# A change to a kernel

A Trainium2 kernel in raw Bass. Each change is traced through the code before it is run; then its result is given, and at the end why.

## The inputs

From the reference program:

~~~python
D_MODEL = 1024
BATCH = 1
SEQ = 128
DEPTH = 2
DEC_BATCH = 1
DEC_SEQ = 256
PAST_LEN = 128
GRID_W = 64
EPS = 1e-6
ATT_HEADS = 8
ATT_KV_HEADS = 2
HEAD_DIM = 64
ATT_GROUP = ATT_HEADS // ATT_KV_HEADS
ATT_W = ATT_HEADS * HEAD_DIM
KV_W = ATT_KV_HEADS * HEAD_DIM
ATT_COLS = ATT_W + 2 * KV_W
WINDOW = 128
BLK = 128
ROPE_BASE = 10000.0
RW_HEADS = 4
RW_HD = 64
RW_W = RW_HEADS * RW_HD
RW_W_RANK = 32
RW_A_RANK = 32
RW_G_RANK = 64
RW_COLS = 3 * RW_W + RW_W_RANK + RW_A_RANK + RW_G_RANK
RW_DECAY_SCALE = 0.606531
RW_GN_EPS = 64e-5
SSD_HEADS = 4
SSD_HD = 64
SSD_W = SSD_HEADS * SSD_HD
SSD_GROUPS = 2
SSD_STATE = 64
SSD_CONV_K = 3
SSD_CONV_DIM = SSD_W + 2 * SSD_GROUPS * SSD_STATE
SSD_CHUNK = 128
SSD_COLS = SSD_W + SSD_CONV_DIM + SSD_HEADS
IN_COLS = ATT_COLS + RW_COLS + SSD_COLS
MIX_W = ATT_W + RW_W + SSD_W
N_EXPERTS = 16
N_GROUPS = 4
EXP_PER_GROUP = N_EXPERTS // N_GROUPS
TOP_K = 2
D_FF = 256
MOE_BLK = 128
kernel_name = 'hybrid_diffusion_prefix_trunk_step'
~~~

The reference program's inputs, by name, type and shape:

~~~text
x_prompt: float32 [1, 128, 1024]
x_sample: float32 [1, 256, 1024]
cache_k: float32 [1, 2, 128, 2, 64]
cache_v: float32 [1, 2, 128, 2, 64]
state_rwkv: float32 [1, 2, 2, 4, 64, 64]
state_ssd: float32 [1, 2, 2, 4, 64, 64]
c: float32 [1, 1024]
c_ctx: float32 [1024]
w_mod: float32 [2, 1024, 6144]
b_mod: float32 [2, 6144]
norm1_w: float32 [2, 1024]
norm2_w: float32 [2, 1024]
w_in: float32 [2, 1024, 2436]
w_out: float32 [2, 1024, 1024]
q_norm_w: float32 [2, 64]
k_norm_w: float32 [2, 64]
attn_sink: float32 [2, 8]
rw_mu: float32 [2, 2, 896]
rw_w0: float32 [2, 2, 256]
rw_w_up: float32 [2, 2, 32, 256]
rw_a0: float32 [2, 2, 256]
rw_a_up: float32 [2, 2, 32, 256]
rw_g_up: float32 [2, 64, 256]
rw_k_k: float32 [2, 256]
rw_k_a: float32 [2, 256]
rw_r_k: float32 [2, 4, 64]
rw_ln_w: float32 [2, 256]
rw_ln_b: float32 [2, 256]
ssd_conv_w: float32 [2, 3, 512]
ssd_conv_b: float32 [2, 512]
ssd_dt_bias: float32 [2, 2, 4]
ssd_a_log: float32 [2, 2, 4]
ssd_d: float32 [2, 4]
ssd_norm_w: float32 [2, 256]
router_w: float32 [1024, 16]
router_bias: float32 [16]
exp_gate: float32 [2, 16, 1024, 256]
exp_up: float32 [2, 16, 1024, 256]
exp_down: float32 [2, 16, 256, 1024]
~~~

## The kernel

This version passes the check below. Parts that the changes do not touch are left out, as marked.

~~~python
import concourse.bass as bass
from concourse import mybir
from contextlib import ExitStack
DEPTH = 2
P = 128
D = 1024
KT = D // P
TILES = 3
COL = [0, P + 1, 2 * P + 1]
W = 3 * P + 1
LAT = COL[1]
TILE_COLUMNS = [(0, LAT), (LAT, COL[2]), (COL[2], W)]
# ... lines 13 to 40 left out
MOD_PLACES = ["start", "norm1", "sc0", "sc2", "pv1", "pv2", "rw", "rw2", "rw3", "ssd", "gate", "norm2", "rows", "held", "tail"]
MOD_AT = {(0, "start"): 1, (0, "norm1"): 3, (0, "sc0"): 1, (0, "sc2"): 1, (0, "pv1"): 1, (0, "pv2"): 1,
          (0, "rw"): 1, (0, "rw2"): 1, (0, "rw3"): 1, (0, "ssd"): 1, (0, "gate"): 1, (0, "norm2"): 1, (0, "tail"): 1,
          (1, "norm1"): 1, (1, "sc0"): 1, (1, "sc2"): 1, (1, "pv1"): 1, (1, "pv2"): 1, (1, "rw"): 1,
# ... lines 45 to 47 left out
def modulation_schedule():
    queue = [(l, c) for l in range(DEPTH) for c in range(MOD_CHUNKS)]
    out = {}
    for l in range(DEPTH):
        for place in MOD_PLACES:
            n = MOD_AT.get((l, place), 0)
# ... lines 54 to 57 left out
def modulation_steps(l, place):
    out, pending = [], []
    for at in [(m, x) for m in range(DEPTH) for x in MOD_PLACES]:
        steps = [("modT", *chunk) for chunk in pending]
        pending = []
        for chunk in MOD_SCHEDULE[at]:
            steps.append(("mod", *chunk))
            steps += [("modT", *x) for x in pending]
            pending = [chunk]
        if at[1] == "norm1":
            steps += [("modT", *x) for x in pending]
            pending = []
        if at == (l, place):
            out = steps
# ... lines 72 to 78 stand in the diff
def chunk_of(q, d):
    if q < CONTEXT_STEPS:
        return q if d == 0 else 1 - q
    return q if d == 0 else 7 - q
def batch_of(q, d):
    return RW_BATCHES.index((chunk_of(q, d) // 2, d))
def recurrence(q):
    out = [("values", q)]
    if q != 0:
# ... lines 88 to 114 stand in the diff
    out += [("ssd_ends", 0), ("factors", 4), ("factors", 5)] + recurrence(4)
    out += [("ssd_states", 0)]
    for step in recurrence(5):
        out.append(step)
        if step[0] == "carry":
            out.append(("fill", "rw3"))
    return out
RW_ORDER = rw_order()
SSD_STATES = [(0, 0), (0, 1), (1, 0), (2, 1)]
ATT_STEPS = [("scores", 0), ("scores", 1), ("values", 0), ("scores", 2), ("values", 1), ("values", 2)]
def key_tiles(t):
    return 3 if t else 1
def columns(names):
    at, out = 0, {}
# ... lines 129 to 137 left out
CONST_COLS, CONST_N = columns([
    ("head", 128), ("ident", 128), ("rot", 128),
    ("inv", 192), ("ident64", 64), ("rw0", 128), ("rw1", 128), ("nd0", 64), ("nd1", 64), ("before", 128),
# ... lines 141 to 150 left out
def psum_plan():
    plan = []
    def g(consumer, *key):
        plan.append((key, consumer))
    def fill(l, place):
        for step in modulation_steps(l, place):
            g("a" if step[0] == "mod" else "v", *step)
    for l in range(DEPTH):
# ... lines 159 to 164 left out
        for c in range(U_TILES):
            g("va"[c % 2], "u", l, c)
            for step in AFTER_U.get(c, ()):
# ... lines 168 to 187 left out
                    for i in range(5):
                        g("v", "rope", l, i)
        for step, t in ATT_STEPS:
            if step == "scores":
                for i in range(8 if t else 2):
                    g("a", "sc", l, t, i)
                if t != 1:
                    fill(l, f"sc{t}")
            else:
                for grp in range(2):
                    for b in range(key_tiles(t)):
                        g("va"[t == 2 and b % 2], "pT", l, t, grp, b)
                g("a", "pv", l, t)
# ... lines 201 to 210 stand in the diff
                k = int(step[-1])
                if k < 4:
                    g("v" if k == 3 else "a", "p", l, b + 1, k)
                    g("a", "p", l, b, k)
                if k > 1:
                    g("v", "t", l, b, k)
                    g("a", "t", l, b + 1, k)
            elif step == "transpose":
                for m in (b, b + 1):
                    g("a", "tT", l, m)
            elif step[:5] == "cross":
                for m in (b, b + 1):
                    g("v", "cross", l, m, int(step[-1]))
            elif step == "merge0":
# ... lines 225 to 228 left out
            elif step == "merge1":
# ... lines 230 to 250 left out
            elif step == "ssd_columns":
                g("a", "dtt", l)
            elif step == "ssd_rows":
                for d in range(2):
                    g("a", "cs", l, 4 * d + b)
            elif step == "ssd_tokens":
                g("a", "xt", l, b)
            elif step == "ssd_scores":
# ... lines 259 to 274 left out
        for half in range(2):
# ... lines 276 to 313 left out
        for step, b in HELD_STEPS:
# ... lines 315 to 345 left out
def homes_of(stream, plan):
    order_of = {key: n for n, (key, _) in enumerate(plan)}
    last, number = [None] * len(HOMES), [0] * len(HOMES)
    home, before, count, early = [], [], [], set()
# ... lines 350 to 381 left out
        last[i] = n
# ... lines 383 to 386 left out
        after = []
# ... lines 388 to 398 left out
    for l in range(DEPTH):
        first = [n for n in loads if stream[n][0][:2] == ("expert", l) and
                 (HOMES[home[n]][0] in ("sq", "hT", "ring") if before[n] is None else stream[before[n]][0][0] == "fixed")]
        at = sorted(loads.index(n) for n in first)
        assert at == list(range(at[0], at[0] + len(at)))
        loads[at[0]:at[0] + len(at)] = sorted(first, key=lambda n: (free_at(n), n))
# ... lines 405 to 410 left out
def program(nc, a):
# ... lines 412 to 416 left out
    with ctx:
        def sb(name, n):
            return ctx.enter_context(nc.sbuf_tensor("sb_" + name, [P, n], fp32))
        def sem(name):
            return ctx.enter_context(nc.semaphore(name))
        def shaped(ap, *dims):
            names = [f"d{i}" for i in range(len(dims))]
            sizes = {k: v for k, v in zip(names[1:], dims[1:])}
            return ap.rearrange(f"p ({' '.join(names)}) -> p {' '.join(names)}", **sizes)
# ... lines 426 to 445 left out
        AREN = 14390
# ... lines 447 to 472 left out
        rw = [arena, 0, AREN]
        kdir = carve(rw, 2, W)
        gate_rw = carve(rw, 2, W)
        bonus = carve(rw, 2, W)
        y_rw = carve(rw, 2, W)
        rv_tm = carve(rw, 2, TILES, P)
        S = [[carve(rw, 4, 64) for _ in range(2)] for _ in range(2)]
        S_kept = carve(rw, 4, 64)
        decay_half = carve(rw, 4, CHUNKS)
        half_total = carve(rw, 4, CHUNKS)
        decay_step = carve(rw, 4, CHUNKS)
        reuse = rw[1]
        qn = carve(rw, 5, W)
        csum = carve(rw, 4, W)
        sgw = carve(rw, 4, W)
        scratch = [arena, rw[1], AREN]
        asig = carve(rw, 4, W)
        mixed_k = carve(rw, 2, W)
        mixed_v = carve(rw, 2, W)
        mixed_lora = carve(rw, 1, W)
# ... lines 493 to 503 left out
        rw2 = [arena, reuse, AREN]
        tail = [u_flat, 0, 13 * (W + 2)]
        spare = [tmp, 0, 2 * W]
        g4 = [carve(rw2, 4, 4, 64) for _ in RW_BATCHES]
        at_o = [[o_flat, (4 + 2 * i) * W, (6 + 2 * i) * W] for i in range(2)]
        kb_tm = [carve(at_o[0], 4, P), carve(at_o[1], 4, P), carve(rw2, 4, P), carve(rw2, 4, P)]
# ... lines 510 to 516 left out
        power = [carve(tail, 2, 4, 64) for _ in range(2)]
        x_sol = carve(tail, 4, 64)
        inv = [carve(tail, 4, 64) for _ in range(2)]
        invT = [carve(tail, 4, 64) for _ in RW_BATCHES]
        cross = [carve(spare, 4, 64) for _ in range(2)]
# ... lines 522 to 530 left out
        ss = [arena, rw2[1], AREN]
# ... lines 532 to 571 left out
        def C(name, rows=slice(0, P)):
            lo, hi = CONST_COLS[name]
            return consts[rows, lo:hi]
# ... lines 575 to 580 left out
        def bc(ap, dim, n):
            ap = ap.unsqueeze(dim)
            shape = list(ap.shape)
            shape[dim] = n
            return ap.broadcast_to(shape)
# ... lines 586 to 594 left out
        psum_filled = sem("psum_filled")
# ... lines 596 to 606 left out
        def filled(eng, *key):
            eng.wait_ge(psum_filled, index[key] + 1)
            return banks[index[key] % 8]
        def read(*key):
            consumer = plan[index[key]][1]
            released[consumer] += 1
            assert read_no[key] == released[consumer], key
            return psum_read[consumer]
        def taken(eng, *key):
            eng.wait_ge(psum_read[plan[index[key]][1]], read_no[key])
# ... lines 617 to 623 left out
        def skip_reads(eng, consumer, l, b):
            first, end = block_groups(l, b)
            before = reads_before(consumer, first)
# ... lines 627 to 646 left out
        shifted_ready = sem("shifted_ready")
        probs_ready = sem("probs_ready")
        kv_copied = sem("kv_copied")
        lora_in_ready = sem("lora_in_ready")
        rw_values_ready = sem("rw_values_ready")
        lora_ready = sem("lora_ready")
        kk_sq_ready = sem("kk_sq_ready")
        kk_root_ready = sem("kk_root_ready")
        qk_root_ready = sem("qk_root_ready")
        gn_root_ready = sem("gn_root_ready")
        bonus_in_ready = sem("bonus_in_ready")
        decay_arg_ready = sem("decay_arg_ready")
        kb_exp_ready = sem("kb_exp_ready")
# ... lines 660 to 665 stand in the diff
        gn_in_ready = sem("gn_in_ready")
        gn_sq_ready = sem("gn_sq_ready")
        conv_ready = sem("conv_ready")
        silu_ready = sem("silu_ready")
        dt_parts = sem("dt_parts")
        cs_ready = sem("cs_ready")
        lat_decay_ready = sem("lat_decay_ready")
        le_arg_ready = sem("le_arg_ready")
        le_ready = sem("le_ready")
        xdd_ready = sem("xdd_ready")
        gated_sq_ready = sem("gated_sq_ready")
        z_ready = sem("z_ready")
        mix_ready = sem("mix_ready")
# ... lines 679 to 772 left out
        def _(pool):
            pool.wait_ge(zeros_set, 1)
            filled(pool, "u", 0, 3)
            pool.dma_start(x_slots.rearrange("(b p) c -> p b c", p=SLOT),
                           bc(o_flat[0:SLOT, 0:D], 1, BLOCKS)).then_inc(slots_cleared, 16)
            pool.dma_start(y_slots[STORED * SLOT:, :].rearrange("(b p) c -> p b c", p=SLOT),
                           bc(o_flat[0:SLOT, 0:D], 1, BLOCKS - STORED)).then_inc(slots_cleared, 16)
# ... lines 780 to 838 left out
        HALVES = (slice(0, 64), slice(64, P))
        @block.tensor
        def _(pe):
# ... lines 842 to 904 left out
            def in_projection(l):
                for c in range(U_TILES):
# ... lines 907 to 920 left out
                    for step in AFTER_U.get(c, ()):
# ... lines 922 to 970 left out
            def attention(l):
                def att_scores(t):
                    c0 = COL[t]
                    if t == 0:
                        banks_ = [open_bank(pe, "sc", l, 0, g) for g in range(2)]
                        pe.wait_ge(rope_ready, l + 1)
                        for m in range(4):
                            for g, side in enumerate(HALVES):
# ... lines 979 to 983 left out
                    for m in range(4):
                        banks_ = [open_bank(pe, "sc", l, t, 2 * m + g) for g in range(2)]
                        for swapped in ("", "_swapped"):
                            for g, side in enumerate(HALVES):
                                mm(banks_[g][:, band:band + P], C("ident" + swapped, side),
                                   C(f"ssd{2 - t}" + swapped, side), not swapped, False)
                        for g, side in enumerate(HALVES):
                            mm(banks_[g][:, 0:2 * P], qn[side, m, c0:c0 + P], qn[side, 4, LAT:W], False, False)
                        for g, side in enumerate(HALVES):
                            mm(banks_[g][:, 2 * P:3 * P], qn[side, m, c0:c0 + P], Lp("kc", side), False, True)\
                                .then_inc(psum_filled, 1)
                def att_values(t):
# ... lines 996 to 1008 left out
                    for b in range(key_tiles(t)):
                        for g, side in enumerate(HALVES):
# ... lines 1011 to 1028 left out
            def sixteen(banks_, at, lhsT, rhs, turned=(0, 1)):
                for j in range(4):
                    last = []
                    for m in range(2):
                        for i, q in enumerate(HALVES):
                            out = HALVES[(i + turned[m]) % 2]
                            ins = mm(banks_[m][out, at + 64 * j:at + 64 * j + 64], lhsT[m][q, j, :], rhs[m][q, j, :])
                        last.append(ins)
                return last
            def eight(bank, at, lhsT, rhs):
                for j in range(4):
                    for q in HALVES:
                        last = mm(bank[q, at + 64 * j:at + 64 * j + 64], lhsT[q, j, :], rhs[q, j, :])
                return last
# ... lines 1043 to 1049 stand in the diff
                else:
                    recurrence_step(l, step, b)
            def ssd_step(l, step, k):
                if step == "ssd_columns":
                    bank = open_bank(pe, "dtt", l)
                    pe.wait_ge(cs_ready, l + 1)
                    for t in range(TILES):
                        for i, src in ((0, dt_t), (1, cs)):
                            c = (2 * t + i) * DT_ROWS
                            last = tr(bank[:, c:c + DT_ROWS], src[0:DT_ROWS, COL[t]:COL[t] + P], DT_ROWS)
                    last.then_inc(psum_filled, 1)
                elif step == "ssd_rows":
                    banks_ = [open_bank(pe, "cs", l, 4 * d + k) for d in range(2)]
                    for d, bank in enumerate(banks_):
# ... lines 1064 to 1066 left out
                elif step == "ssd_tokens":
                    bank = open_bank(pe, "xt", l, k)
                    pe.wait_ge(silu_ready, l + 1)
                    for i in range(3):
                        last = tr(bank[:, i * P:(i + 1) * P], u[:, UX + i, 1 + COL[k]:1 + COL[k] + P])
                    last.then_inc(psum_filled, 1)
                elif step == "ssd_scores":
                    for g, p in enumerate(HALVES):
                        bank = open_bank(pe, "gt", l, k, g)
                        mm(bank[:, 0:P], u[p, UB, 1 + COL[k]:1 + COL[k] + P],
                           u[p, UC, 1 + COL[k]:1 + COL[k] + P]).then_inc(psum_filled, 1)
                elif step == "ssd_states":
                    bank = open_bank(pe, "hst", l)
                    pe.wait_ge(xdd_ready, l + 1)
                    for i, (t, d) in enumerate(SSD_STATES):
                        for g in range(2):
                            p = 64 * g
# ... lines 1084 to 1090 stand in the diff
                    for k in range(2):
                        for c, q in enumerate(HALVES):
                            c0 = COL[t] + CHUNK * c
                            for half, p in enumerate(HALVES):
                                at = (2 * i + k) * P
                                last = mm(banks_[half][q, at:at + P], kb[p, k, d, i, c0:c0 + CHUNK],
# ... lines 1097 to 1102 stand in the diff
                        c0 = COL[t] + CHUNK * c
                        for half, p in enumerate(HALVES):
                            last = mm(banks_[half][q, i * 64:i * 64 + 64], ar[p, d, i, 0, c0:c0 + CHUNK],
                                      kb[p, 1, d, i, c0:c0 + CHUNK])
                            if i and c:
                                last.then_inc(psum_filled, 1)
# ... lines 1109 to 1123 stand in the diff
                            taken(pe, "p", l, b, k - 1)
                        last = sixteen(banks_, 256, pw[::-1], pwT[::-1], (1, 0))
                        if k < 3:
                            last = sixteen(banks_, 0, pwT[::-1], pw[::-1], (1, 0))
                        for ins in last:
# ... lines 1129 to 1134 stand in the diff
                        else:
                            pe.wait_ge(powers_plus_one, len(RW_BATCHES) * l + b + k - 1)
                        if k > 2:
                            for m in pair:
                                taken(pe, "t", l, m, k - 1)
                        for ins in sixteen(banks_, 0, [pwT[0], pwT[1] if k == 4 else cross[1]], inv):
                            ins.then_inc(psum_filled, 1)
                elif step == "transpose":
                    banks_ = [open_bank(pe, "tT", l, m) for m in pair]
                    for m in pair:
                        taken(pe, "t", l, m, 4)
                    one = bc(C("ident64"), 1, 4)
                    for ins in sixteen(banks_, 0, inv, [one, one]):
                        ins.then_inc(psum_filled, 1)
                elif step[:5] == "cross":
                    k = int(step[-1])
                    banks_ = [open_bank(pe, "cross", l, m, k) for m in pair]
                    if k:
                        for m in pair:
                            taken(pe, "t", l, m, 5)
                    else:
                        pe.wait_ge(cross_left_ready, len(RW_BATCHES) * l + b + 2)
                    for ins in sixteen(banks_, 0, [g4[m][:, :, 2, :] for m in pair], inv):
                        ins.then_inc(psum_filled, 1)
                elif step == "merge0":
                    banks_ = [open_bank(pe, "t", l, m, 5) for m in pair]
                    taken(pe, "cross", l, b + 1, 0)
                    taken(pe, "tT", l, b + 1)
                    for ins in sixteen(banks_, 0, [invT[m] for m in pair], cross):
                        ins.then_inc(psum_filled, 1)
                    banks_ = [open_bank(pe, "tt", l, m, 0) for m in pair]
                    for m in range(2):
                        eight(banks_[m], 0, cross[m], invT[pair[m]]).then_inc(psum_filled, 1)
                elif step == "merge1":
                    banks_ = [open_bank(pe, "tt", l, m, 1) for m in pair]
                    taken(pe, "cross", l, b + 1, 1)
                    for m in pair:
                        taken(pe, "tt", l, m, 0)
                    for ins in sixteen(banks_, 0, cross, [invT[m] for m in pair]):
                        ins.then_inc(psum_filled, 1)
            def recurrence_step(l, step, q):
                if step == "factors":
                    b = q
                    t, d = RW_BATCHES[b]
                    c0 = COL[t]
                    bank = open_bank(pe, "kbt", l, b)
                    for i in range(2):
                        for k in range(2):
                            at = (2 * i + k) * P
                            last = tr(bank[:, at:at + P], kb[:, k, d, i, c0:c0 + P])
                    last.then_inc(psum_filled, 1)
                    return
                chain, old = int(q >= CONTEXT_STEPS), S[int(q >= CONTEXT_STEPS)][q % 2]
                chunks = [chunk_of(q, d) for d in range(2)]
                sides = [HALVES[c % 2] for c in chunks]
                starts = [COL[c // 2] + CHUNK * (c % 2) for c in chunks]
                tiles = [c // 2 for c in chunks]
                batches = [batch_of(q, d) for d in range(2)]
# ... lines 1193 to 1199 stand in the diff
                            last = mm(bank[side, 64 * j:64 * j + 64], g4[batches[d]][side, j, 0, :],
                                      rv_tm[side, j // 2, tiles[d], p])
                    last.then_inc(psum_filled, 1)
                elif step == "carry":
                    banks_ = [open_bank(pe, "rS", l, q, half) for half in range(2)]
                    if q == CONTEXT_STEPS:
                        pe.wait_ge(state_ready, l + 1)
                    else:
                        taken(pe, "st", l, q - 1, 1)
                    for i in range(2):
                        for d, side in enumerate(sides):
                            for half, p in enumerate(HALVES):
                                last = mm(banks_[half][side, i * 64:i * 64 + 64],
                                          ar[p, d, i, 0, starts[d]:starts[d] + CHUNK], old[p, 2 * d + i, :])
                                if i and d:
# ... lines 1215 to 1220 stand in the diff
                    rhs = r_rhs if q else r_values[0]
                    for j in range(4):
                        for d, side in enumerate(sides):
                            last = mm(bank[side, 64 * j:64 * j + 64], invT[batches[d]][side, j, :], rhs[side, j, :])
                    last.then_inc(psum_filled, 1)
                elif step == "state":
                    banks_ = [open_bank(pe, "st", l, q, d) for d in range(2)]
                    taken(pe, "kbt", l, batches[1])
                    for j in range(4):
                        for d, side in enumerate(sides):
                            i, p = j // 2, HALVES[j % 2]
                            mm(banks_[d][p, i * 64:i * 64 + 64], kb_tm[slot_of(batches[d])][side, 2 * i, p],
                               rv_tm[side, i, tiles[d], p], i == 0, False)
                    taken(pe, "x", l, q)
                    for j in range(4):
                        for d, side in enumerate(sides):
                            i, p = j // 2, HALVES[j % 2]
                            last = mm(banks_[d][p, i * 64:i * 64 + 64], kb_tm[slot_of(batches[d])][side, 2 * i + 1, p],
# ... lines 1239 to 1241 left out
                elif step == "output":
                    banks_ = [open_bank(pe, "y", l, q, d) for d in range(2)]
                    taken(pe, "x", l, q)
                    for k, left in ((1, None), (3, x_sol)):
                        for j in range(4):
                            for d, side in enumerate(sides):
                                i, p = j // 2, HALVES[j % 2]
                                lhsT = rv_tm[side, i, tiles[d], p] if left is None else left[side, j, :]
                                last = mm(banks_[d][p, i * 64:i * 64 + 64], lhsT, g4[batches[d]][side, j, k, :],
# ... lines 1251 to 1253 left out
                    if q:
                        bank = open_bank(pe, "yS", l, q)
                        for i in range(2):
                            for d in range(2):
                                for p in HALVES:
# ... lines 1259 to 1281 left out
            def ssd_output(l, t):
# ... lines 1283 to 1287 left out
                for d in range(2):
                    for g in range(2):
                        for hh, p in enumerate(HALVES):
# ... lines 1291 to 1296 left out
                for d in range(2):
                    src = shaped(Lp("sssd"), 4, 64) if t == 1 + d else h_mid
                    for g, hh in ((0, 0), (1, 1), (0, 1), (1, 0)):
                        q = HALVES[g]
                        last = mm(banks_[g][HALVES[hh], 0:P], src[q, 2 * d + hh, :],
# ... lines 1302 to 1324 left out
            def moe(l):
# ... lines 1326 to 1370 left out
                def transposed(b):
# ... lines 1372 to 1378 left out
                    for k in range(KT):
                        last = nc.tensor.transpose(bank[:, k * SLOT:(k + 1) * SLOT], tokens[:, k * P:(k + 1) * P],
                                                   C("ident64", half))
# ... lines 1382 to 1415 left out
                def add_held(banks_, t, blocks, gathered_too):
# ... lines 1417 to 1422 left out
                    for b in blocks:
                        taken(pe, "down", l, STORED + b)
                        for i in range(4):
                            for half, bank in zip(HALVES, banks_):
# ... lines 1427 to 1446 left out
                def more(b):
# ... lines 1448 to 1456 left out
                    with pe.Else():
                        first, end = block_groups(l, b)
                        pe.wait_ge(psum_filled, first)
                        for consumer in "av":
                            pe.wait_ge(psum_read[consumer], reads_before(consumer, first))
                        pe.nop().then_inc(psum_filled, end - first)
# ... lines 1463 to 1493 left out
        def _(act):
# ... lines 1495 to 1542 left out
            def shifts(before, first, segments):
                for k in range(KT):
                    act.wait_ge(h_scaled, before + k + 1)
                    for g, lo, hi in segments:
                        last = f(hT[:, k, lo:hi], hT[:, k, lo:hi], ACT.Identity,
                                 bias=mod[:, first + k, g:g + 1])
                    last.then_inc(h_ready, 1)
            def in_projection(l):
                for c in range(U_TILES):
# ... lines 1552 to 1565 left out
                    for step in AFTER_U.get(c, ()):
# ... lines 1567 to 1667 left out
            def rwkv_step(l, step, b):
# ... lines 1669 to 1676 left out
                if step == "ssd_columns":
# ... lines 1678 to 1680 left out
                elif step == "ssd_rows":
# ... lines 1682 to 1684 left out
                elif step == "ssd_carry":
                    taken(act, "cs", l, 7)
                    f(ce, le[:, :, LAT:W], ACT.Exp).then_inc(lat_decay_ready, 1)
                elif step == "ssd_tokens":
                    bank = filled(act, "xt", l, b)
                    f(x_tm[:, b, :], bank[:, 0:3 * P], ACT.Copy).then_inc(read("xt", l, b), 1)
                elif step == "ssd_decays":
                    act.wait_ge(le_arg_ready, 8 * l + 4 * (b + 1))
                    part = le[:, 4 * b:4 * b + 4, :]
                    f(part, part, ACT.Exp).then_inc(le_ready, 1)
                elif step[:5] == "power":
                    k = int(step[-1])
                    if k == 3:
                        filled(act, "t", l, b, 3)
                        bank = filled(act, "p", l, b, 3)
# ... lines 1700 to 1705 stand in the diff
                            elif k == 2:
                                act.wait_ge(powers_plus_one, len(RW_BATCHES) * l + b + 1)
                            copy(power[m].rearrange("p k j n -> p (k j) n"), "p", l, b + m, k)
                    if k > 1:
                        copy(inv[1], "t", l, b + 1, k)
                elif step == "transpose":
                    for m in (b, b + 1):
                        copy(invT[m], "tT", l, m)
                elif step == "merge0":
                    copy(inv[1], "t", l, b + 1, 5)
                    copy(invT[b + 1], "tt", l, b + 1, 0)
                elif step == "merge1":
                    copy(invT[b + 1], "tt", l, b + 1, 1)
# ... lines 1719 to 1816 left out
        def _(dve):
# ... lines 1818 to 1823 left out
            def tt(out, x, y, op):
                return v.tensor_tensor(out, x, y, op)
# ... lines 1826 to 1843 left out
            def fill(l, place):
                for kind, ml, c in modulation_steps(l, place):
# ... lines 1846 to 1849 left out
                    bm = bc(C(f"bmod{ml}")[:, 4 * c:4 * c + 4], 2, 2)
                    tt(out, shaped(bank[:, 0:P], 4, 32)[:, :, 0:2], bm, ALU.add).then_inc(read("modT", ml, c), 1)
                    for scale, name, last_chunk in ((scale1, "n1", 3), (scale2, "n2", 9)):
                        if c == last_chunk:
                            taken(dve, "modT", ml, c)
                            sc = mod[:, 4 * c - 4:4 * c + 4, :]
                            link(stt(scale, sc, 1.0, bc(C(f"{name}_{ml}"), 2, 2), ALU.add, ALU.mult))
# ... lines 1857 to 1875 left out
            def attention(l):
# ... lines 1877 to 1896 left out
                def probabilities(t):
# ... lines 1898 to 1900 left out
                    for i in range(0, 8, 4):
# ... lines 1902 to 1913 left out
                        tt(out, bc(bc(C("ident"), 1, 2), 1, 2), bc(shaped(total, 2, 2), 3, P), ALU.mult)\
# ... lines 1915 to 1959 left out
            def decay_sums(l):
# ... lines 1961 to 1968 left out
                for t in range(TILES):
                    part = csum[:, :, COL[t]:COL[t] + P].rearrange("p k (c n) -> p k c n", n=CHUNK)
                    last = tt(part, part, bc(half_total[:, :, 2 * t:2 * t + 2], 3, CHUNK), ALU.add)
# ... lines 1972 to 2005 left out
                last.then_inc(factors_ready, 1)
            def first_states(l):
                latent = shaped(Lp("srw"), 4, 64)
                for d in range(2):
                    k = slice(2 * d, 2 * d + 2)
                    c = chunk_of(CONTEXT_STEPS, d)
                    last = tt(S[1][0][:, k, :], latent[:, k, :], bc(decay_half[:, k, c], 2, 64), ALU.mult)
                last.then_inc(state_ready, 1)
                tt(decay_step[:, 0:2, 0:5], decay_half[:, 0:2, 0:5], decay_half[:, 0:2, 1:6], ALU.mult)
                last = tt(decay_step[:, 2:4, 1:6], decay_half[:, 2:4, 1:6], decay_half[:, 2:4, 0:5], ALU.mult)
                link(last)
                v.tensor_copy(decay_step[:, 0:2, 1], decay_half[:, 0:2, 1])
                link(v.tensor_copy(decay_step[:, 2:4, 0], decay_half[:, 2:4, 0]))
# ... lines 2019 to 2025 stand in the diff
                else:
                    recurrence_step(l, step, b)
            def ssd_step(l, step, k):
                if step == "ssd_args":
                    d, row = k // 4, 32 * (k // 4) + k % 4
                    dve.wait_ge(lat_decay_ready, l + 1)
                    taken(dve, "dtt", l)
                    for t in range(TILES):
                        part = le[:, k, COL[t]:COL[t] + P]
                        last = stt(part, part, dtc[:, t, 1, row:row + 1], C(f"ssd{d}"), ALU.subtract, ALU.add)
                    last.then_inc(le_arg_ready, 1)
                elif step == "ssd_queries":
                    if k == 0:
# ... lines 2039 to 2045 left out
                    q, r = HALVES[g], 4 * d + 2 * g
                    tt(ce[q, r:r + 2, :], ce[q, r:r + 2, :], bc(u[q, UC, 1 + LAT:1 + W], 1, 2), ALU.mult)
                elif step == "ssd_values":
                    taken(dve, "xt", l, k)
                    xv = x_tm[:, k, 0:2 * P].rearrange("p (h c) -> p h c", h=4)
                    for d in range(2):
                        tt(xdt[:, k, d, :, :], xv, bc(dtc[:, k, 0, 32 * d:32 * d + 4], 2, 64), ALU.mult)
                elif step == "ssd_scores":
# ... lines 2054 to 2059 left out
                    for g in range(2):
                        bank = filled(dve, "gt", l, k, g)
                        for r in (2 * g, 4 + 2 * g):
                            x = le[:, r:r + 2, COL[k]:COL[k] + P]
                            last = tt(x, x, bc(bank[:, 0:P], 1, 2), ALU.mult)
                        last.then_inc(read("gt", l, k, g), 1)
                elif step == "ssd_ends":
                    taken(dve, "gt", l, TILES - 1, 1)
                    for i, (t, d) in enumerate(SSD_STATES):
                        last = tt(xdd[:, i, :, :], xdt[:, t, d, :, :], bc(decay_in[:, i, :], 2, 64), ALU.mult)
                    last.then_inc(xdd_ready, 1)
                elif step == "ssd_states":
                    init = shaped(Lp("sssd"), 4, 64)
                    bank = filled(dve, "hst", l)
                    for i, (t, d) in enumerate(SSD_STATES):
                        src = shaped(bank[:, i * P:(i + 1) * P], 2, 64)
                        if t == 0:
                            v.tensor_copy(state_ssd[l][:, 2 * d:2 * d + 2, :], src)
                        else:
                            for g, q in enumerate(HALVES):
                                for hh in range(2):
                                    last = stt(h_mid[q, 2 * d + hh, :], init[q, 2 * d + hh, :],
# ... lines 2082 to 2117 stand in the diff
                elif step[:5] == "power" and step != "power1":
                    k = int(step[-1])
                    if k < 4:
                        if k == 3:
                            filled(dve, "t", l, b + 1, 2)
                        taken(dve, "p", l, b + 1, k - 1)
                        tt(cross[1], power[1][:, 1, :, :], one, ALU.add).then_inc(powers_plus_one, 1)
                    if k == 3:
                        bank = filled(dve, "p", l, b + 1, 3)
                        dve.wait_ge(powers_plus_one, len(RW_BATCHES) * l + b + 2)
                        tt(power[1][:, 1, :, :], four(bank, 256), one, ALU.add).then_inc(read("p", l, b + 1, 3), 1)
                    bank = filled(dve, "t", l, b, k)
                    if k == 2:
                        dve.wait_ge(matrices_ready, len(RW_BATCHES) * l + b + 1)
                    else:
                        taken(dve, "t", l, b, k - 1)
                    tt(inv[0], inv[0], four(bank), ALU.add).then_inc(read("t", l, b, k), 1)
                elif step[:5] == "cross":
                    k = int(step[-1])
                    mask = C("inv")[:, 64 * (1 + k):64 * (2 + k)]
                    for m in range(2):
                        bank = filled(dve, "cross", l, b + m, k)
                        tt(cross[m], four(bank), bc(mask, 1, 4), ALU.mult).then_inc(read("cross", l, b + m, k), 1)
                elif step == "merge0":
                    bank = filled(dve, "t", l, b, 5)
                    v.tensor_copy(inv[0], four(bank)).then_inc(read("t", l, b, 5), 1)
                    bank = filled(dve, "tt", l, b, 0)
                    v.tensor_copy(invT[b], four(bank)).then_inc(read("tt", l, b, 0), 1)
                elif step == "merge1":
                    bank = filled(dve, "tt", l, b, 1)
                    v.tensor_copy(invT[b], four(bank)).then_inc(read("tt", l, b, 1), 1)
            def recurrence_step(l, step, q):
# ... lines 2150 to 2157 left out
                elif step == "state":
                    if q:
# ... lines 2160 to 2163 left out
                        for d in range(2):
                            k = slice(2 * d, 2 * d + 2)
                            last = tt(S_kept[:, k, :], old[:, k, :], bc(decay_step[:, k, chunk_of(q, d)], 2, 64), ALU.mult)
# ... lines 2167 to 2268 left out
            def add_gated(bank, n, first, segments):
                for g, lo, hi in segments:
                    last = stt(xT[:, n, lo:hi], bank[:, lo:hi], mod[:, first + n, g:g + 1], xT[:, n, lo:hi],
                               ALU.mult, ALU.add)
                return last
            def routing(l):
# ... lines 2275 to 2279 left out
                first, more = rt[:, 17, 16:32], rt[:, 17, 32:48]
# ... lines 2281 to 2288 left out
                link(tt(g3(2), g3(1), bc(C("rbias"), 1, TILES), ALU.add))
# ... lines 2290 to 2301 left out
                def first_max(x, rank, n, w1, w2, w3):
                    m = rt[:, w1, 0:TILES]
                    link(v.tensor_reduce(m, x, X, ALU.max))
                    link(tt(w2, x, bc(m, 2, n), ALU.is_equal))
                    link(tt(w2, w2, bc(C(rank), 1, TILES), ALU.mult))
                    link(v.tensor_reduce(m, w2, X, ALU.max))
                    link(tt(w3, w2, bc(m, 2, n), ALU.is_equal))
                first_max(small4(7), "rank4", 4, 10, small4(8), small4(9))
                inside = g4v(11)
                link(v.tensor_copy(inside, bc(small4(9), 3, 4)))
# ... lines 2312 to 2318 left out
                ts(first, C("rank16"), -float(SLOT), float(EXPERTS * SLOT), ALU.mult, ALU.add)
# ... lines 2320 to 2322 left out
                tt(g3(19), shaped(bank[:, 0:48], TILES, 16), bc(first, 1, TILES), ALU.add).then_inc(read("pos", l), 1)
# ... lines 2324 to 2326 left out
                link(tt(cmp[:, 0:MOST, :], bc(count, 1, MOST), limits, ALU.is_gt))
# ... lines 2328 to 2331 left out
                link(tt(g3(20), g3(20), bc(more, 1, TILES), ALU.mult))
# ... lines 2333 to 2344 left out
                link(tt(cmp, bc(ends, 1, MORE), bc(C("block"), 2, EXPERTS), ALU.is_le))
# ... lines 2346 to 2355 left out
                link(tt(w12, w12, bc(rt[:, 10, 4:7], 1, 2), ALU.mult))
                fill(l, "rows")
            def moe(l):
# ... lines 2359 to 2371 left out
                def shares(t):
                    slots = bc(shaped(C("slot"), HELD, SLOT), 2, 2)
# ... lines 2374 to 2517 left out
def constants():
# ... lines 2519 to 2531 left out
    c = {
        "head": same(64), "ident": np.eye(P), "rot": rot, "ident64": small(np.eye(P)), "before": strict[0],
        "inv": np.concatenate([small(same(16))] + [small(same(2 * n) - same(n) + np.eye(P)) for n in (16, 32)], 1),
    }
    for d in range(2):
        c[f"rw{d}"] = np.concatenate([small(strict[d]), small(incl[d])], 1)
        c[f"nd{d}"] = small(strict[1 - d] * same(16))
# ... lines 2539 to 2568 left out
def kernel(**inputs):
# ... lines 2570 to 2660 left out
    rw = r["new_rw"].reshape(DEPTH, 2, 64, 2, 2, 64).transpose(0, 3, 4, 1, 5, 2).reshape(1, DEPTH, 2, 4, 64, 64)
    sd = r["new_ssd"].reshape(DEPTH, 2, 64, 2, 2, 64).transpose(0, 3, 1, 4, 5, 2).reshape(1, DEPTH, 2, 4, 64, 64)
    return (np.ascontiguousarray(y[None, 0:P]), np.ascontiguousarray(y[None, LAT:]), cache(r["new_k"]),
            cache(r["new_v"]), np.ascontiguousarray(rw), np.ascontiguousarray(sd))
~~~

## The check

Each version is built for the chip and then run in the instruction-level simulator with its race detector on. The run must end, and the outputs must be finite and agree with the reference within bounds. A version can fail by a data race, a semaphore race, a deadlock, NaN or inf, wrong values, a read of memory that it has not written, or a refusal by the build. The simulator fills memory that was never written with NaN and refuses most reads of bytes that still belong to an earlier tile.

## Change 1, to the kernel above

~~~diff
--- before.py
+++ after.py
@@ -72,7 +72,7 @@
     assert not pending
     return out
 RW_BATCHES = [(0, 0), (0, 1), (1, 0), (2, 1), (2, 0), (1, 1)]
-RW_STEPS = ["matrices", "power1", "power2", "power3", "power4", "transpose", "cross0", "merge0", "cross1", "merge1"]
+RW_STEPS = ["power1", "power2", "power3", "power4", "transpose", "cross0", "merge0", "cross1", "merge1"]
 CHUNK = 64
 CHUNKS = 2 * TILES
 CONTEXT_STEPS = 2
@@ -88,27 +88,26 @@
         out.append(("carry", q))
     out += [("solve", q), ("state", q), ("output", q)]
     return out[:-2] + out[-1:] if q == CHUNKS - 1 else out
-SSD_BESIDE = {
-    (0, "matrices"): [("ssd_columns", 0), ("ssd_rows", 0)],
-    (0, "power1"): [("ssd_rows", 1)], (0, "power2"): [("ssd_rows", 2)],
-    (0, "power3"): [("ssd_rows", 3)], (0, "power4"): [("ssd_carry", 0)],
-    (0, "transpose"): [("ssd_tokens", 0)], (0, "cross0"): [("fill", "rw"), ("ssd_tokens", 1)], (0, "merge0"): [("ssd_tokens", 2)],
-    (0, "cross1"): [("ssd_args", 0)], (0, "merge1"): [("ssd_args", 1)],
-    (2, "matrices"): [("ssd_args", 2)], (2, "power1"): [("ssd_args", 3)],
-    (2, "power2"): [("ssd_decays", 0), ("ssd_args", 4)], (2, "power3"): [("ssd_args", 5)],
-    (2, "power4"): [("ssd_args", 6)], (2, "transpose"): [("ssd_args", 7)], (2, "cross0"): [("ssd_decays", 1)],
-    (2, "merge0"): [("ssd_queries", 0)], (2, "cross1"): [("ssd_queries", 1)], (2, "merge1"): [("ssd_queries", 2)],
-    (4, "matrices"): [("fill", "rw2"), ("ssd_queries", 3)], (4, "power1"): [("ssd_values", 0)], (4, "power2"): [("ssd_values", 1)],
-    (4, "power3"): [("ssd_values", 2)], (4, "transpose"): [("ssd_scores", 0)], (4, "cross0"): [("ssd_scores", 1)],
-    (4, "merge0"): [("ssd_scores", 2)]}
+BESIDE = {
+    (0, "power1"): [("ssd_rows", 3), ("ssd_carry", 0)], (0, "power2"): [("products", 2)],
+    (0, "power3"): [("products", 3)], (0, "power4"): [("ssd_tokens", 0)], (0, "transpose"): [("ssd_tokens", 1)],
+    (0, "cross0"): [("fill", "rw"), ("ssd_tokens", 2)], (0, "merge0"): [("ssd_args", 0)],
+    (0, "cross1"): [("bases", 2), ("ssd_args", 1)], (0, "merge1"): [("ssd_args", 2)],
+    (2, "power1"): [("products", 4), ("ssd_args", 3)], (2, "power2"): [("products", 5), ("ssd_decays", 0)],
+    (2, "power3"): [("ssd_args", 4)], (2, "power4"): [("ssd_args", 5)], (2, "transpose"): [("ssd_args", 6)],
+    (2, "cross0"): [("ssd_args", 7)], (2, "merge0"): [("ssd_decays", 1), ("ssd_queries", 0)],
+    (2, "cross1"): [("bases", 4), ("ssd_queries", 1)], (2, "merge1"): [("ssd_queries", 2)],
+    (4, "power1"): [("fill", "rw2"), ("ssd_queries", 3)], (4, "power2"): [("ssd_values", 0)],
+    (4, "power3"): [("ssd_values", 1)], (4, "power4"): [("ssd_values", 2)], (4, "transpose"): [("ssd_scores", 0)],
+    (4, "cross0"): [("ssd_scores", 1)], (4, "merge0"): [("ssd_scores", 2)]}
 def rw_order():
-    out = []
+    out = [("products", 0), ("products", 1), ("bases", 0), ("ssd_columns", 0)] + [("ssd_rows", k) for k in range(3)]
     behind = {0: [], 2: [("factors", 0), ("factors", 1)] + recurrence(0) + recurrence(1),
               4: [("factors", 2), ("factors", 3)] + recurrence(2) + recurrence(3)}
     for first in (0, 2, 4):
         extra = behind[first]
         for n, step in enumerate(RW_STEPS):
-            out += [(step, first)] + SSD_BESIDE.get((first, step), [])
+            out += [(step, first)] + BESIDE.get((first, step), [])
             k = -(-len(extra) // (len(RW_STEPS) - n))
             out += extra[:k]
             extra = extra[k:]
@@ -201,10 +200,11 @@
                 if t:
                     fill(l, f"pv{t}")
         for step, b in RW_ORDER:
-            if step == "matrices":
+            if step == "products":
+                for half in range(2):
+                    g("v", "g4", l, b, half)
+            elif step == "bases":
                 for m in (b, b + 1):
-                    for half in range(2):
-                        g("v", "g4", l, m, half)
                     for half in range(2):
                         g("v", "nd", l, m, half)
             elif step[:5] == "power":
@@ -660,6 +660,7 @@
         ar_exp_ready = sem("ar_exp_ready")
         factors_ready = sem("factors_ready")
         state_ready = sem("state_ready")
+        powers_ready = sem("powers_ready")
         matrices_ready = sem("matrices_ready")
         powers_plus_one = sem("powers_plus_one")
         cross_left_ready = sem("cross_left_ready")
@@ -1043,7 +1044,7 @@
             def rwkv_step(l, step, b):
                 if step == "fill":
                     fill(l, b)
-                elif step in RW_STEPS:
+                elif step in RW_STEPS or step in ("products", "bases"):
                     inverse_step(l, step, b)
                 elif step[:4] == "ssd_":
                     ssd_step(l, step, b)
@@ -1084,7 +1085,7 @@
                             last = mm(bank[p:p + 64, i * P:(i + 1) * P], x_tm[:, t, 2 * P + p:2 * P + p + 64],
                                       xdd[:, i, 2 * g:2 * g + 2, :])
                     last.then_inc(psum_filled, 1)
-            def matrices(l, b):
+            def products(l, b):
                 t, d = RW_BATCHES[b]
                 banks_ = [open_bank(pe, "g4", l, b, half) for half in range(2)]
                 for i in range(2):
@@ -1097,6 +1098,8 @@
                                           ar[p, d, i, :, c0:c0 + CHUNK])
                                 if i and k and c:
                                     last.then_inc(psum_filled, 1)
+            def powers(l, b):
+                t, d = RW_BATCHES[b]
                 banks_ = [open_bank(pe, "nd", l, b, half) for half in range(2)]
                 for i in range(2):
                     for c, q in enumerate(HALVES):
@@ -1109,15 +1112,17 @@
             def inverse_step(l, step, b):
                 pair = (b, b + 1)
                 pw, pwT = [power[m][:, 0, :, :] for m in range(2)], [power[m][:, 1, :, :] for m in range(2)]
-                if step == "matrices":
+                if step == "products":
                     if b == 0:
                         pe.wait_ge(factors_ready, 2 * l + 2)
+                    products(l, b)
+                elif step == "bases":
                     for m in pair:
-                        matrices(l, m)
+                        powers(l, m)
                 elif step[:5] == "power":
                     k = int(step[-1])
                     if k == 1:
-                        pe.wait_ge(matrices_ready, len(RW_BATCHES) * l + b + 2)
+                        pe.wait_ge(powers_ready, len(RW_BATCHES) * l + b + 2)
                     if k < 4:
                         banks_ = [open_bank(pe, "p", l, m, k) for m in pair[::-1]]
                         if k > 1:
@@ -1129,6 +1134,8 @@
                             ins.then_inc(psum_filled, 1)
                     if k > 1:
                         banks_ = [open_bank(pe, "t", l, m, k) for m in pair]
+                        if k == 2:
+                            pe.wait_ge(matrices_ready, len(RW_BATCHES) * l + b + 2)
                         if k == 4:
                             for m in pair:
                                 taken(pe, "p", l, m, 3)
@@ -1193,7 +1200,7 @@
                 if step == "values":
                     bank = open_bank(pe, "rv", l, q)
                     for d in range(2):
-                        taken(pe, "tt", l, batches[d], 1)
+                        taken(pe, "g4", l, batches[d], 1)
                     for j in range(4):
                         for d, side in enumerate(sides):
                             p = HALVES[j % 2]
@@ -1215,6 +1222,8 @@
                                     last.then_inc(psum_filled, 1)
                 elif step == "solve":
                     bank = open_bank(pe, "x", l, q)
+                    for d in range(2):
+                        taken(pe, "tt", l, batches[d], 1)
                     taken(pe, "rv", l, q)
                     if q:
                         taken(pe, "rS", l, q, 1)
@@ -1700,6 +1709,8 @@
                         f(power[0][:, 1, :, :], shaped(bank[:, 256:512], 4, 64), ACT.Copy)\
                             .then_inc(read("p", l, b, 3), 1)
                     elif k < 3:
+                        if k == 1:
+                            act.wait_ge(matrices_ready, len(RW_BATCHES) * l + b + 2)
                         for m in (1, 0):
                             if k == 2 and m == 0:
                                 filled(act, "t", l, b, 2)
@@ -2019,7 +2030,7 @@
             def rwkv_step(l, step, b):
                 if step == "fill":
                     fill(l, b)
-                elif step in RW_STEPS:
+                elif step in RW_STEPS or step in ("products", "bases"):
                     inverse_step(l, step, b)
                 elif step[:4] == "ssd_":
                     ssd_step(l, step, b)
@@ -2082,36 +2093,39 @@
                                                chunk_decay[q, i - 2, 2 * g + hh:2 * g + hh + 1], src[q, hh, :],
                                                ALU.mult, ALU.add)
                     last.then_inc(read("hst", l), 1)
-            def matrices(l, b):
-                d = RW_BATCHES[b][1]
-                s = b % 2
-                for half in range(2):
-                    bank = filled(dve, "g4", l, b, half)
-                    mask = bc(bc(C(f"rw{d}"), 1, 2), 1, 2)
-                    tt(g4[b].rearrange("p j (a k) n -> p j a (k n)", k=2)[:, half::2, :, :],
-                       shaped(bank[:, :], 2, 2, P), mask, ALU.mult)\
-                        .then_inc(read("g4", l, b, half), 1)
-                for half in range(2):
-                    bank = filled(dve, "nd", l, b, half)
-                    tt(power[s][:, 0, half::2, :], shaped(bank[:, 0:P], 2, 64), bc(C(f"nd{d}"), 1, 2), ALU.mult)\
-                        .then_inc(read("nd", l, b, half), 1)
-                taken(dve, "nd", l, b, 1)
-                tt(power[s][:, 1, :, :], g4[b][:, :, 2, :], bc(C("inv")[:, 0:64], 1, 4), ALU.mult)
-                if s == 0:
-                    last = tt(inv[0], power[0][:, 0, :, :], bc(C("ident64"), 1, 4), ALU.add)
-                else:
-                    for i, q in enumerate(HALVES):
-                        last = tt(inv[1][HALVES[1 - i]], power[1][q, 0, :, :], bc(C("ident64", q), 1, 4), ALU.add)
-                last.then_inc(matrices_ready, 1)
             def inverse_step(l, step, b):
                 pair = (b, b + 1)
                 one = bc(C("ident64"), 1, 4)
                 def four(bank, at=0):
                     return shaped(bank[:, at:at + 256], 4, 64)
-                if step == "matrices":
-                    for m in pair:
-                        matrices(l, m)
-                    dve.wait_ge(matrices_ready, len(RW_BATCHES) * l + b + 2)
+                if step == "products":
+                    mask = bc(bc(C(f"rw{RW_BATCHES[b][1]}"), 1, 2), 1, 2)
+                    for half in range(2):
+                        bank = filled(dve, "g4", l, b, half)
+                        tt(g4[b].rearrange("p j (a k) n -> p j a (k n)", k=2)[:, half::2, :, :],
+                           shaped(bank[:, :], 2, 2, P), mask, ALU.mult)\
+                            .then_inc(read("g4", l, b, half), 1)
+                elif step == "bases":
+                    if b:
+                        taken(dve, "t", l, b - 2, 4)
+                        filled(dve, "t", l, b - 1, 4)
+                    for s, m in enumerate(pair):
+                        for half in range(2):
+                            bank = filled(dve, "nd", l, m, half)
+                            tt(power[s][:, 0, half::2, :], shaped(bank[:, 0:P], 2, 64),
+                               bc(C(f"nd{RW_BATCHES[m][1]}"), 1, 2), ALU.mult).then_inc(read("nd", l, m, half), 1)
+                    taken(dve, "g4", l, b + 1, 1)
+                    for s, m in enumerate(pair):
+                        tt(power[s][:, 1, :, :], g4[m][:, :, 2, :], bc(C("inv")[:, 0:64], 1, 4), ALU.mult)\
+                            .then_inc(powers_ready, 1)
+                    if b:
+                        filled(dve, "cross", l, b - 1, 1)
+                    taken(dve, "nd", l, b + 1, 1)
+                    tt(inv[0], power[0][:, 0, :, :], one, ALU.add).then_inc(matrices_ready, 1)
+                    for i, q in enumerate(HALVES):
+                        last = tt(inv[1][HALVES[1 - i]], power[1][q, 0, :, :], bc(C("ident64", q), 1, 4), ALU.add)
+                    last.then_inc(matrices_ready, 1)
+                    dve.wait_ge(powers_ready, len(RW_BATCHES) * l + b + 2)
                     for m in pair:
                         left = g4[m][:, :, 2, :]
                         tt(left, left, one, ALU.add).then_inc(cross_left_ready, 1)
~~~

### Trace

1. Hunks in order.
 - `RW_STEPS` loses "matrices" (nine steps).
 - `BESIDE` and `rw_order` place "products" per batch and "bases" per pair, and move the ssd steps.
 - The plan splits g4 and nd groups.
 - `powers_ready` is a new semaphore.
 - PE `rwkv_step` dispatch admits the new names, and `matrices` splits into `products` and `powers`.
 - PE power1 waits `powers_ready`; PE power2 adds a `matrices_ready` wait before the t products.
 - PE "values" waits for g4, and "solve" takes over the tt wait.
 - ACT power1 waits `matrices_ready`.
 - DVE dispatch and DVE `inverse_step` are split; buffers are g4[b], power[0..1], inv[0..1].

2. Order produced. It starts products 0, products 1, bases 0, ssd_columns, ssd_rows 0..2. Pair 0 then runs power1, rows 3, carry, power2, products 2, power3, products 3, and so on to cross1, bases 2, args 1, merge1. Pair 2 has products 4 at power1, products 5 at power2 and bases 4 after cross1. Each batch 0..5 gets one products, each pair one bases, and each products precedes its bases. The ssd steps all survive: rows 0..3, tokens 0..2, args 0..7, decays 0..1, queries 0..3, values 0..2, scores 0..2. fill rw still comes before rw2.

3. Extras. For pair 2 there are 2+4+5=11 entries. With 9 steps the first takes ceil(11/9)=2 (factors 0,1), the next ceil(9/8)=2 (values 0, solve 0), then one each for seven steps. Pair 4 has 12: 2, 2, 2, 1, then five singles. Nothing is dropped, because the last step takes ceil(len/1).

4. Does the PSUM plan agree with the engines? For products the plan gives g4 (b,0),(b,1); PE opens `"g4", l, b, half` in that order and DVE reads them so. For bases the plan gives nd for m=b then b+1, halves inside; PE calls `powers(l, m)` over the pair and DVE loops `for s, m` then half. Increments: in products `if i and k and c` fires once for each half. The nd loop's increment `if i and c` also fires once for each half. `read()` assertions on "v" therefore hold, with bases 2 standing between cross1 and merge1 in plan, PE and DVE alike.

5. First pair on DVE. Is g4 visible before power[s][1] reads it? `taken(dve, "g4", l, b + 1, 1)` waits on the last of the four g4 reads, and `psum_read` counts completions. Is power[s][0] visible to inv? `taken(dve, "nd", l, b + 1, 1)` precedes both inv writes. Is the in-place `left` update ordered after the reads of g4[m][2]? Both power[s][1] writes increment `powers_ready`, and DVE waits 6l+b+2: values 2, 4, 6 in layer 0 and 8, 10, 12 in layer 1, against two increments for each pair. The counts match exactly.

6. PE power1 waits only `powers_ready` b+2. It reads power[0..1], both halves. The `[.,0]` halves were written by earlier DVE instructions; the Trainium skill describes VectorE's queue as strict FIFO, and DVE's own nd wait orders the b+1 writes only for inv. Is anything unfinished? The g4 wait does not cover nd, but the increments on `powers_ready` come from later DVE operations. The removed version relied on the same kind of completion for its power[s][1] write. There is also a bank route: nd reads complete before later counts of "v". This holds to that extent.

7. Now ACT can overwrite power early. PE may fill p(b+1,1) while DVE still computes inv from power[.,0]. ACT power1 has `act.wait_ge(matrices_ready, 6l + b + 2)` before both copies. `matrices_ready` gets one increment after inv[0] and one on the last of the two inv[1] halves, thus 2 for each pair. That hazard is closed on the line itself.

8. PE power2 reads inv[0], inv[1] for t. Power1 no longer proves them written. `if k == 2: pe.wait_ge(matrices_ready, ... + 2)` stands before `sixteen(banks_, 0, ..., inv)`. DVE's own accumulation into inv[0] waits b+1, which is the inv[0] increment. k=3 and k=4 go through `taken(... "t", k - 1)`.

9. Bases 2 runs before merge1 of pair 0. Last readers of power: the t k=4 products (pwT[0], pwT[1]). `filled(dve, "t", l, 1, 4)` covers both, and PE's nd fills come later in PE order anyway. inv: transpose, cross0 and cross1 read it; `filled(dve, "cross", l, 1, 1)` is the second bank's final increment, so both inv reads ended. ACT's last write to inv[1] (t,1,5) was awaited by PE through `taken(pe, "t", l, m, 5)` before cross1, so the WAW is ordered transitively. Does merge1 need inv or power? It reads cross and invT only. cross is untouched by bases. Bases 4 repeats this with batches 2 and 3.

10. `cross_left_ready`: bases 2 raises it to 4 before pair 2's cross0 waits 4; pair 0's cross0 waits 2 and was met by bases 0. One engine increments in order, so no foreign increment replaces an owed one. g4[2..3] plane 2 is separate from g4[0..1] used by cross1.

11. Products 2 at power2 writes g4[2] earlier than before. g4 lies over `reuse` (qn, csum, sgw and scratch). PE's g4 product waited `factors_ready` 2l+2 before products 0, and g4[2] is filled later in PE order. SSD sources cs and dt_t, wherever they lie, are read by ssd_columns (both) and rows 0..3 (cs) before products 2 on PE, so a filled g4 bank also follows those reads. The full placement is in left-out lines.

12. "values" q reads plane 0 of g4 and rv_tm. For q=0 the batches are 0,1; q=2,3 gives 2,3; q=4,5 gives 4,5. `taken(pe, "g4", ..., 1)` covers both halves. invT is first read in "solve", where the tt waits now stand before the products. carry, state and output do not read invT directly, and output waits for x, which follows solve. No lost order is found among the printed readers.

13. SSD counts. Carry follows rows 3, so `taken(act, "cs", l, 7)` is met by an earlier group. args 0 at merge0 waits `lat_decay_ready` from an earlier step. decays 0 needs 8l+4: args 0..3 end at (2,power1), and decays 0 is at (2,power2). decays 1 needs 8l+8: args 7 is at (2,cross0), decays 1 at (2,merge0), ahead of queries 0. Tokens end before values; values 2 at (4,power4) precedes scores 0.

14. Could a cycle arise? Every new wait names an event of an earlier or the same step: ACT power1 on DVE bases, DVE bases on PE cross1 and nd, PE solve on merge1. PE bases waits only for banks eight groups back, all in earlier places. All engines walk the same `RW_ORDER`, so this is acyclic. Bank recycling follows the plan indices, which moved consistently. The weight stream's `homes_of` depends on plan positions in left-out lines; no printed line breaks there. ACT's dispatch tail for unknown names is left out too; "products" and "bases" match none of its printed branches, as "matrices" did not.

15. Weighing: no fault appears in the printed lines. The riskiest new access is DVE's write of inv[0..1] for the next pair before merge1, closed by `filled(dve, "cross", l, b - 1, 1)`; beside it is ACT's overwrite of power, closed by its `matrices_ready` wait. Remaining doubt rests on overlays and the weight schedule that are not printed. The forecast is a pass.

Verdict before the run: it passes the check (chance of passing: 88 in 100).

### Result

The version passed the check.

## Why change 1 passed

A near version failed with a data race:

~~~text
RaceCondition: Single-core race (core 0)
WRITE(sb_u) without proper synchronization with prior op READ(sb_u) which is DVE instruction #226, but this WRITE is only synchronized with DVE instructions through #224.
Prior Instruction I-12010 : DVE TensorTensor out=[dt.float32@sb_u_set+496896:[[7740, 64], [1, 256]]] in=[dt.float32@sb_u_set+512:[[7740, 64], [1, 256]], dt.float32@sb_consts_set+576:[[3956, 64], [0, 4], [1, 64]]] op=AluOpType.add 
Current Instruction I-10291 : ACT Activation wait:S[psum_filled]>=115 out=[dt.float32@sb_u_set+512:[[7740, 128], [1, 512]]] in=[dt.float32@bank2_set:[[512, 128], [1, 512]], 0, 1, 0] func=ActivationFunctionType.Copy  update:S[psum_read_by_scalar]++1
~~~

From that version to this one:

~~~diff
--- before.py
+++ after.py
@@ -1710,4 +1710,6 @@
                             .then_inc(read("p", l, b, 3), 1)
                     elif k < 3:
+                        if k == 1:
+                            act.wait_ge(matrices_ready, len(RW_BATCHES) * l + b + 2)
                         for m in (1, 0):
                             if k == 2 and m == 0:
~~~

The easiest place to break is the gap between `powers_ready` and `matrices_ready`. PE may start power1 once `powers_ready` is met, while DVE is still forming `inv[0]` and `inv[1]` from `power[0]` and `power[1]`. ACT then copies the product over `power[1]`. The line that holds it is `act.wait_ge(matrices_ready, len(RW_BATCHES) * l + b + 2)` at `k == 1`. `matrices_ready` rises by two for each pair, the second time on the last `inv[1]` half, so it covers every such read.

The near version differs only by lacking that wait. Its message names an ACT Copy to `sb_u` at +512, 512 columns wide, against DVE #226, which reads +512 on 64 partitions and adds the identity. By the carve order of `tail`, `power[1]` starts at 512 and `inv[1]` at 1536. The output offset 496896 is 64*7740+1536, which is `inv[1]` on the upper half. So #226 is the first `inv[1]` half. ACT waited only on `psum_filled`, ordered through #224, which is likely the second `powers_ready` write. The deciding rule, that an overwrite needs an ordering path from the earlier read, comes from the message.

The trace in hindsight. Step 7 decided it, with the right counter and the right hazard; step 15 ranks it second, after the early `inv` write that step 9 closes. Recounts agree: 11 and 12 extras, `powers_ready` 2, 4, 6 then 8, 10, 12, two `matrices_ready` increments for each pair.

Step 6 closes loosely: "There is also a bank route" is not traced for every pair. What carries it is DVE's in-order completion, and the message's "through #224" treats DVE instructions as such a prefix.

Steps 11 and 14 leaned on left-out lines for the arena overlay, the weight stream and ACT's remaining branches. The pass settles those doubts for the simulator; no chip run is shown.

To carry over. When one ready semaphore is split so that a consumer may start before the producer's last reads of a buffer, check every engine that later overwrites that buffer, here ACT through PE's result, for an ordering path from those reads, such as a wait on the later semaphore.
